# A change to a kernel

A Trainium2 kernel in Tile. Each change is traced through the code before it is run; then its result is given, and at the end why.

## The inputs

From the reference program:

~~~python
D_MODEL = 1024
BATCH = 1
SEQ = 1024
DEPTH = 1
ATTN_HEADS = 8
HEAD_DIM = 64
ATTN_WIDTH = ATTN_HEADS * HEAD_DIM
CONV_WIDTH = D_MODEL - ATTN_WIDTH
CONV_KERNEL = 31
D_FF = 2816
FFN_KERNEL = 3
BLOCK_Q = 128
IN_WIDTH = 3 * ATTN_WIDTH + 2 * CONV_WIDTH
EPS = 1e-6
kernel_name = "hybrid_stickbreak_conformer_convffn"
_drawn_inputs = setup_inputs
def setup_inputs(seed: int = 0) -> dict:
    key = jax.random.key(seed)
    ks = jax.random.split(key, 16)
    f32 = jnp.float32
    out_scale = (2.0 * DEPTH) ** -0.5
    def nrm(k, shape, s):
        return jax.random.normal(k, shape, f32) * s
    return {
        "x": jax.random.normal(ks[0], (BATCH, SEQ, D_MODEL), f32),
        "norm1_g": 1.0 + nrm(ks[1], (DEPTH, D_MODEL), 0.02),
        "w_in": nrm(ks[2], (DEPTH, D_MODEL, IN_WIDTH), D_MODEL ** -0.5),
        "q_norm_g": 1.0 + nrm(ks[3], (DEPTH, HEAD_DIM), 0.02),
        "k_norm_g": 1.0 + nrm(ks[4], (DEPTH, HEAD_DIM), 0.02),
        "conv_dw_w": nrm(ks[5], (DEPTH, CONV_KERNEL, CONV_WIDTH), CONV_KERNEL ** -0.5),
        "conv_dw_b": nrm(ks[6], (DEPTH, CONV_WIDTH), 0.01),
        "conv_ln_g": 1.0 + nrm(ks[7], (DEPTH, CONV_WIDTH), 0.02),
        "conv_ln_b": nrm(ks[8], (DEPTH, CONV_WIDTH), 0.01),
        "w_out": nrm(ks[9], (DEPTH, D_MODEL, D_MODEL), D_MODEL ** -0.5 * out_scale),
        "norm2_g": 1.0 + nrm(ks[10], (DEPTH, D_MODEL), 0.02),
        "w_up": nrm(ks[11], (DEPTH, D_MODEL, 2 * D_FF), D_MODEL ** -0.5),
        "ffn_dw_w": nrm(ks[12], (DEPTH, FFN_KERNEL, D_FF), FFN_KERNEL ** -0.5),
        "ffn_dw_b": nrm(ks[13], (DEPTH, D_FF), 0.01),
        "w_down": nrm(ks[14], (DEPTH, D_FF, D_MODEL), D_FF ** -0.5 * out_scale),
    }
def setup_inputs(seed=0):
    import zlib
    import numpy as np
    out = dict(_drawn_inputs(seed))
    spreads = {}
    factors = {'norm1_g': 5.309,
     'q_norm_g': 8.0,
     'k_norm_g': 8.0,
     'conv_dw_b': 8.0,
     'conv_ln_g': 22.666,
     'conv_ln_b': 46.503,
     'norm2_g': 5.506,
     'ffn_dw_b': 32.201}
    for name, (base, spread) in spreads.items():
        noise = np.random.default_rng([zlib.crc32(name.encode()), seed]).standard_normal(out[name].shape)
        drawn = base * np.exp(spread * noise) if base else spread * noise
        out[name] = __import__('jax').numpy.asarray(drawn.astype(out[name].dtype))
    for name, factor in factors.items():
        out[name] = (out[name] * factor).astype(out[name].dtype)
    return out
~~~

## The kernel

This version passes the check below. Parts that the changes do not touch are left out, as marked.

~~~python
from contextlib import ExitStack
import concourse.bass as bass
import concourse.tile as tile
from concourse import mybir
from concourse._compat import with_exitstack
from concourse.masks import make_identity
F32 = mybir.dt.float32
F32R = mybir.dt.float32r
BF16 = mybir.dt.bfloat16
AF = mybir.ActivationFunctionType
ALU = mybir.AluOpType
AX = mybir.AxisListType
PSUM = bass.MemoryType.PSUM
P = 128
S = 1024
D = 1024
NT = S // P
ND = D // P
H = 8
DH = 64
CW = 512
KC = 31
# ... lines 23 to 49 left out
        self.in_turn, self.given, self.taken = in_turn, {}, {}
        self.free = {name: [(0.0, i) for i in range(n)] for name, n in slots.items()}
        self.ops, self.tokens = [], []
    def token(self, name, free=False):
        t = Plan.Token(name)
        if name in self.in_turn and not free:
            t.turn = self.given.get(name, 0)
            self.given[name] = t.turn + 1
        self.tokens.append(t)
        return t
    def held(self, name, index):
        t = Plan.Token(name)
        t.index = index
# ... lines 63 to 65 left out
    def add(self, cost, *args):
        if not isinstance(cost, dict):
            cost, args = {cost: args[0]}, (lambda eng, f=args[1]: f(),) + args[2:]
        op = Plan.Op()
        op.cost, op.emit, op.key = cost, args[0], args[1]
        op.after = list(args[2]) if len(args) > 2 else []
        op.takes = list(args[3]) if len(args) > 3 else []
        op.end, op.engine, op.n, op.kb = None, None, len(self.ops), 512
        self.ops.append(op)
        return op
# ... lines 76 to 90 left out
        at = {e: busy.get(e, 0.0) for e in ("PE", "ACT", "DVE", "POOL", "SP")}
# ... lines 92 to 105 left out
        low = 0
# ... lines 107 to 176 left out
):
# ... lines 178 to 186 left out
    def f32(ap):
        return ap.bitcast(F32)
    cst = ctx.enter_context(tc.tile_pool(name="cst", bufs=1))
    ps_ctx = ExitStack()
    ps_ = ps_ctx.enter_context(tc.tile_pool(name="ps", bufs=1, space=PSUM, reuse_waits="tile"))
    def bank(token, shape, name, dt=F32):
        return ps_.tile(shape, dt, tag=f"{token.name}{token.index}", name=name)
    dram = ctx.enter_context(tc.tile_pool(name="dram", bufs=1, space=bass.MemoryType.DRAM))
    x_part = [dram.tile([P, D], F32, tag=f"xp{t}", name=f"x_part{t}") for t in range(NT)]
    conv_d = [dram.tile([P, 2, ND // 2, S // 2], F32, tag=f"conv{n}", name=f"conv_d{n}") for n in range(2)]
    x2_d = [dram.tile([P, D], F32, tag=f"x2{t}", name=f"x2_d{t}") for t in range(NT)]
    act_d = [dram.tile([P, S], F32, tag=f"act{f}", name=f"act_d{f}") for f in range(NF)]
    def const(shape, dt, name):
        return cst.tile(shape, dt, tag=name, name=name)
    const([P, 8], F32, "pad")
# ... lines 202 to 209 stand in the diff
    ident_r = const([P, P], F32R, "ident_r")
    nc.vector.tensor_copy(ident_r, made)
    ident = f32(ident_r)
    zero_b = const([P, P], BF16, "zero_b")
    nc.vector.memset(zero_b, 0.0)
# ... lines 215 to 220 left out
    at, n_rows = {}, 0
    for name, size in sizes:
        at[name] = n_rows
# ... lines 224 to 232 left out
        nc.gpsimd.tensor_scalar(dst, sums, scale, EPS, op0=ALU.mult, op1=ALU.add)
# ... lines 234 to 237 left out
    def mm3(ps, a_hi, a_lo, b_hi, b_lo, first, last):
        nc.tensor.matmul(ps, a_hi, b_hi, start=first, stop=False)
        nc.tensor.matmul(ps, a_hi, b_lo, start=False, stop=False)
        nc.tensor.matmul(ps, a_lo, b_hi, start=False, stop=last)
    HS = S // 2
    junk = const([P, DH], F32, "junk")
    qkv_ctx = ExitStack()
    qkvp = qkv_ctx.enter_context(tc.tile_pool(name="qkvp", bufs=1, reuse_waits="tile"))
# ... lines 246 to 254 left out
    hp0 = in_ctx.enter_context(tc.tile_pool(name="hp0", bufs=1, side="right", reuse_waits="tile"))
    hp = hp_ctx.enter_context(tc.tile_pool(name="hp", bufs=1, side="right", reuse_waits="tile"))
    cp = conv_ctx.enter_context(tc.tile_pool(name="cp", bufs=1, side="right", reuse_waits="tile"))
    n_whl, n_raw_of = [0], [0]
    def whl(shape, dt, name, index=None):
# ... lines 260 to 263 left out
    def raw(shape, dt, name, index=None):
# ... lines 265 to 268 left out
    def wide(token, shape, name, dt=F32):
# ... lines 270 to 274 left out
    for i in range(8):
        wp.tile([P, D], F32, tag=f"whl{i}", name=f"whl_first{i}")
    for i in range(4):
        convp.tile([P, S], F32, tag=f"co{i}", name=f"co_first{i}")
    for i in range(4):
        cp.tile([P, KC - 1 + S], F32, tag=f"pad{i}", name=f"pad_first{i}")
    def squares(token, name):
        return cp.tile([P, 512], F32, tag=f"squares{token.index}", name=name)
    h_hi, h_lo = [], []
# ... lines 284 to 296 stand in the diff
    def part_of(big_tile, i, words):
        return big_tile[:, i * words:(i + 1) * words]
    def in_order(start_at):
        last = {}
        for ins in nc.cur_bb.bb.instructions[start_at:]:
            if ins.engine in ORDERED:
                if ins.engine in last:
                    tc.add_manual_dep(ins, last[ins.engine].name, mybir.DependencyInfo(
# ... lines 305 to 308 left out
    for i in range(16):
        nc.tensor.matmul(idle, ident_b, zero_b.unsqueeze(1).to_broadcast([P, 4, P]), start=True, stop=True)
    done, big, nbs, ones_of, qkv = {}, {}, [None] * 4, [], {}
# ... lines 312 to 314 left out
        return op
    def norm_in(t, x, at_):
        xt = xs[t // 2][:, t % 2, :]
# ... lines 318 to 324 stand in the diff
        r.users += [c]
        h_ready[t] = []
        for i in range(2):
            s = plan.token("s")
            def turn(i=i, s=s):
                d["pt", i] = bank(s, [P, 4, P], f"hT{t}_{i}")
                for k in range(4):
                    nc.tensor.transpose(d["pt", i][:, k, :], xt[:, (4 * i + k) * P:(4 * i + k + 1) * P], ident)
# ... lines 333 to 335 left out
            e = add("DVE", 690, lambda i=i, where=where: nc.vector.tensor_tensor(
                h_lo[t // 4][where], d["pt", i], f32(h_hi[t // 4][where]), op=ALU.subtract), T(at_ + 1), [b])
# ... lines 338 to 341 left out
    def weights(name, srcs, shape, at_, key=None):
        d, room = {}, plan.token("wt")
        room.only = (2, 3) if name.startswith("glu") and key is not None else (0, 1)
# ... lines 345 to 349 left out
        def high():
            d["hi"], d["lo"] = [whl([P] + shape, F32R, f"{part}_{name}", r.index) for part, r in zip(("hi", "lo"), d["rooms"])]
            nc.scalar.copy(d["hi"], d["raw"])
        x = add("SP", 3500, load, T(at_ - LEAD_LOAD) if key is None else key, [], [room])
        a = add("ACT", 1060, high, T(at_ - LEAD_W), [x], d["rooms"])
        b = add({"DVE": 1300, "POOL": 2450}, lambda eng: (nc.vector if eng == "DVE" else nc.gpsimd).tensor_tensor(
            d["lo"], d["raw"], f32(d["hi"]), op=ALU.subtract), T(at_ - LEAD_W + 0.5), [a])
# ... lines 357 to 359 left out
    def project_weights(part, blk, at_, keys_=(None, None)):
# ... lines 361 to 367 left out
            d["sq"], d["rs"] = [small.tile([P, 8], F32, tag=f"{tag}8_{r.index}", name=f"{tag}_{name}") for tag in ("sq", "rs")]
# ... lines 369 to 381 left out
    def project(part, blk, ws, pairs, ats):
        done.setdefault((part, blk), [])
        for pair, at_ in zip(pairs, ats):
# ... lines 385 to 389 left out
                    def products(i=i, kk=kk, tok=tok, d=d, o=o, n=n, pair=pair):
                        if (part, blk) not in qkv:
                            qkv[part, blk] = qkvp.tile([P, NT, 256], F32, tag=f"{part}{blk}", name=f"{part}{blk}")
                        if i == kk == 0:
                            d["ps"] = bank(o, [P, 2, 256], f"{part}{blk}_{pair}")
                        w = ws[kk]
                        for k in range(4 * kk, 4 * kk + 4):
                            mm3(d["ps"][:, i, :], h_hi[n][:, k, tok], h_lo[n][:, k, tok], w["hi"][:, k % 4, :], w["lo"][:, k % 4, :],
                                k == 0, k == ND - 1)
# ... lines 399 to 403 left out
            def dst(d=d, pair=pair):
                return qkv[part, blk][:, 2 * pair:2 * pair + 2, :]
            if part == "v":
                a = add({"ACT": 590, "DVE": 690}, lambda eng, d=d, dst=dst: (nc.scalar.copy if eng == "ACT" else nc.vector.tensor_copy)(
                    dst(), d["ps"]), T(at_ + 6), [m])
                o.users += [a]
                done[part, blk] += [a]
                continue
            done[part, blk].append(normalized(f"{part}{blk}_{pair}", d, o, m, lambda dst=dst: dst().rearrange("p t c -> p (t c)"), at_ + 6))
    HALF = (KC - 1) // 2
    NE = HALF + HS
    conv_done, co, co_tokens = [], {}, [plan.token("wt", free=True) for c in range(3)]
# ... lines 416 to 425 stand in the diff
    def glu(c, ws, ats, conv_at, conv_to):
        nbt, d = plan.token("nb"), {}
        bodies = []
        def clear():
            d["pad"] = cp.tile([P, KC - 1 + S], F32, tag=f"pad{nbt.index}", name=f"cpad{c}").rearrange("p (e t) -> p e t", e=2)
            nc.gpsimd.memset(d["pad"][:, :, :HALF], 0.0)
        first = add("POOL", 150, clear, T(ats[0]), [], [nbt])
        for n, at_ in zip(range(2), ats):
            gate = None
            for j, part in enumerate("ba"):
                o, m = plan.token("o"), None
                e = {}
                for k in range(ND):
                    def products(k=k, part=part, o=o, e=e, n=n):
                        if k == 0:
                            e["ps"] = bank(o, [P, 512], f"glu_{part}{c}_{n}")
                        hi, lo = ws[part]["hi"], ws[part]["lo"]
                        mm3(e["ps"], hi[:, k, :], lo[:, k, :], h_hi[n][:, k, :], h_lo[n][:, k, :], k == 0, k == ND - 1)
# ... lines 444 to 456 left out
                    f = add("DVE", 690, lambda e=e, body=body, apart=apart: nc.vector.tensor_tensor(body(), apart(), body(), op=ALU.mult), T(at_ + 11), [m, gate])
                    bodies.append(f)
                o.users += [f]
        xsum, cacc, za, zb = [plan.token(name) for name in ("xsum", "cacc", "z", "z")]
        def both_sums(eng):
            d["xs"], d["c"] = scratch(xsum, NE), scratch(cacc, HS)
            (nc.gpsimd if eng == "POOL" else nc.vector).tensor_tensor(d["xs"], d["pad"][:, 0, :], d["pad"][:, 1, :], op=ALU.add)
        def key(i, of):
            return T(conv_at + (conv_to - conv_at) * i / of)
        last = add({"POOL": 1360, "DVE": 700}, both_sums, key(0, 1), bodies + norm_done + params_ready, [xsum, cacc])
# ... lines 467 to 497 left out
            last = add("POOL", 1310, lambda e=e: nc.gpsimd.tensor_tensor(d["c"], d["c"], e["t"], op=ALU.add), key(m, 16), [x, last])
# ... lines 499 to 507 left out
        e1 = add("DVE", 760, lambda: nc.vector.tensor_tensor(d["c"], d["c"], d["a"], op=ALU.subtract), key(1, 1), [last, a, b])
        e2 = add("DVE", 760, lambda: nc.vector.tensor_tensor(out_view()[:, 0, :], d["a"], out_view()[:, 0, :], op=ALU.add), key(1, 1), [first, b, e1])
        e3 = add("DVE", 760, lambda: nc.vector.tensor_tensor(out_view()[:, 1, :], d["c"], d["b"], op=ALU.subtract), key(1, 1), [e1, e2])
# ... lines 511 to 517 left out
    conv_normed, conv_stored = [], [[], []]
    def conv_norm(n, at_):
        half = slice(n * HS, (n + 1) * HS)
        d, normed = {}, []
        for t in range(4):
            s, r = plan.token("s"), plan.token("ln")
            def turn(t=t, s=s):
                d["pt", t] = bank(s, [P, 512], f"ln{n}_{t}")
                for c in range(4):
                    nc.tensor.transpose(d["pt", t][:, c * P:(c + 1) * P], co[c][:, n * HS + t * P:n * HS + (t + 1) * P], ident)
            def stats(t=t, r=r):
                st, d["mv", t], d["rs", t] = [small.tile([P, m], F32, tag=f"{tag}{r.index}", name=f"{tag}{n}_{t}") for tag, m in (("st", 6), ("mv", 2), ("lr", 1))]
# ... lines 530 to 536 stand in the diff
            b = add("DVE", 800, stats, k, [a], [r])
            c = add("POOL", 1450, lambda t=t: rstd(d["rs", t], d["mv", t][:, 1:2], 1.0), k, [b])
            f = add("DVE", 690, normal, k, [c] + conv_normed)
# ... lines 540 to 542 left out
        turned = []
        for c in range(4):
            s, r = plan.token("s"), plan.token("squares")
# ... lines 546 to 552 stand in the diff
            def dst(c=c):
                return co[c][:, half]
            def parts(c=c):
                return [d[part, c // 2][:, c % 2, :] for part in ("hi", "lo")]
            if c % 2 == 0:
                two = [plan.token("nb", free=True) for _ in range(2)]
                stores = []
            def high(c=c, parts=parts, dst=dst, two=two):
                if c % 2 == 0:
                    for part, token in zip(("hi", "lo"), two):
                        d[part, c // 2] = cp.tile([P, KC - 1 + S], F32R, tag=f"pad{token.index}", name=f"conv_{part}{n}_{c}")[:, :S].rearrange(
                            "p (c t) -> p c t", c=2)
                        nbs[token.index] = None
                nc.scalar.copy(parts()[0], dst())
# ... lines 567 to 570 left out
            m = add("POOL", 1310, lambda c=c, dst=dst: nc.gpsimd.tensor_tensor(dst(), dst(), d["gate", c], op=ALU.mult), k, [f])
# ... lines 572 to 575 left out
            e = add({"DVE": 690, "POOL": 1310}, lambda eng, parts=parts, dst=dst: (nc.vector if eng == "DVE" else nc.gpsimd).tensor_tensor(
                parts()[1], dst(), f32(parts()[0]), op=ALU.subtract), k, [h])
# ... lines 578 to 608 left out
        for which, cols, n in (("a", cols_a, n_rows), ("b", cols_b, KC * NC)):
# ... lines 610 to 612 left out
                nc.tensor.transpose(d["pt"][:, :n], rows[which][:n, :], ident[:n, :n])
            a = add("PE", 120, turn, T(30), [x], [s])
            b = add("DVE", 250, lambda cols=cols, n=n, d=d: nc.vector.tensor_copy(cols[:, :n], d["pt"][:, :n]), T(30), [a])
# ... lines 616 to 644 left out
    for part, blk, at_, pairs in (("k", 0, 124, (0, 1, 2, 3)), ("q", 0, 147, (0, 1, 2, 3)), ("v", 1, 170, (2, 3, 0, 1))):
# ... lines 646 to 649 left out
        tok = slice((t % 4) * P, (t % 4 + 1) * P)
        for k in range(ND):
            def products(k=k):
                if k == 0:
                    d["ps"] = bank(o, [P, 512], f"qk{t}")
                if "both" not in qkv:
                    qkv["both"] = both = qkvp.tile([P, NT, 512], F32, tag="qk1", name="qk1")
                    qkv["q", 1], qkv["k", 1] = both[:, :, :256], both[:, :, 256:]
                hi, lo = [w_qk[k // 2][part].rearrange("p k b c -> p k (b c)") for part in ("hi", "lo")]
                mm3(d["ps"], h_hi[t // 4][:, k, tok], h_lo[t // 4][:, k, tok], hi[:, k % 2, :], lo[:, k % 2, :], k == 0, k == ND - 1)
# ... lines 660 to 671 left out
        words = bank(one_token, [P, S // 2], "one")
# ... lines 673 to 681 left out
    def queries_keys(t):
        tok = slice((t % 4) * P, (t % 4 + 1) * P)
# ... lines 684 to 689 left out
            def products(k=k):
                if k == 0:
                    d["ps"] = bank(o, [P, 512], f"qk{t}")
                hi, lo = [w_qk[k // 2][part].rearrange("p k b c -> p k (b c)") for part in ("hi", "lo")]
                mm3(d["ps"], h_hi[0][:, k, tok], h_lo[0][:, k, tok], hi[:, k % 2, :], lo[:, k % 2, :], k == 0, k == ND - 1)
# ... lines 695 to 698 left out
        room = plan.token("squares")
        def square():
            d["sq"], d["rs"] = [small.tile([P, 8], F32, tag=f"{tag}8_{room.index}_", name=f"{tag}_qk{t}") for tag in ("sq", "rs")]
# ... lines 702 to 709 left out
        b = add("DVE", 620, lambda: nc.vector.tensor_reduce(d["sq"], d["squares"].rearrange("p (h d) -> p h d", d=DH), axis=AX.X, op=ALU.add),
                key(0.5), [a])
        c = add("POOL", 1900, lambda: rstd(d["rs"], d["sq"], 1.0 / DH), key(0.5), [b])
        e = add("DVE", 750, scale, key(0.5), [c])
        room.users += [b]
# ... lines 715 to 718 left out
    early, late = {}, {}
    base = 0.0
    def late_room():
# ... lines 722 to 727 stand in the diff
        return big[name]
    def unit(h):
        blk = h // 4
        ready = list(qk_done.values()) if blk else done["k", 0]
        kst, khl = plan.token("kst"), plan.token("khl") if h else plan.token("nb", free=True)
        stage = {}
        def staged():
            if h:
                stage["k"] = part_of(kept("keys"), 0, S)
# ... lines 737 to 740 left out
        def split_op(part, dst, e, key, after, token):
            d = {}
            def high(eng):
                d["t"] = dst().rearrange("p (t a d) -> p t a d", a=2, d=DH)
                d["src"] = qkv[part, blk][:, :, (h % 4) * DH:(h % 4 + 1) * DH]
                if eng == "ACT":
                    nc.scalar.copy(d["t"][:, :, e, :], d["src"])
                else:
                    nc.gpsimd.tensor_scalar(d["t"][:, :, e, :], d["src"], 1.0, 0.0, op0=ALU.mult, op1=ALU.add)
            def low():
                nc.gpsimd.tensor_tensor(d["t"][:, :, 1 - e, :], d["src"], f32(d["t"][:, :, e, :]), op=ALU.subtract)
# ... lines 752 to 755 left out
        for i in range(2):
# ... lines 757 to 761 left out
                    nc.tensor.transpose(d["pt"][:, j * P:(j + 1) * P], keys[:, (4 * i + j) * P:(4 * i + j + 1) * P], ident_r)
            def out_of(eng, i=i, d=d):
                copy = nc.scalar.copy if eng == "ACT" else nc.vector.tensor_copy
# ... lines 765 to 770 left out
        vst = plan.token("vst")
        v2 = split_op("v", lambda: part_of(kept("rest"), vst.index, S), h % 2, base - 1.5, k2 + done["v", blk] + second_used, vst)
        if not blk:
            early["v"], early["all"] = v2, v2 + k2
        return kst, k_ready, vst, v2
    for h, half in [(h, half) for h in range(H) for half in range(2)]:
        blk, c0, e = h // 4, (h % 4) * DH, h % 2
        mine = slice(c0, c0 + DH)
        if half == 0:
            kst, k_ready, vst, v2 = unit(h)
# ... lines 781 to 787 stand in the diff
        def turn(d=d, h=h, half=half, s=s):
            d["pt"] = bank(s, [P, 512], f"qT{h}_{half}")
            for i in range(4):
                nc.tensor.transpose(d["pt"][:, i * P:(i + 1) * P], d["twice"][:, i, :, :].rearrange("p a d -> p (a d)"), ident)
        def q_high(d=d, room=room):
            d["ql"], d["qh"] = part_of(kept("rest"), 4 + room.index, 512), part_of(kept("keys"), 6 + room.index, 512)
# ... lines 794 to 799 stand in the diff
        q_ready = add("DVE", 740, q_low, base - 2.4, [b])
        qd.users += [x, a]
        s.users += [b, q_ready]
        if not blk:
            early["all"] = early["all"] + [x]
        q = d
        i = base
        for g in (2 * half, 2 * half + 1):
            ws = []
            for u in range(2):
# ... lines 810 to 844 left out
                def scan(d=d, o=o, w=w):
                    nb = d["nb"]
                    rev = nb[:, S - 1:o - 1:-1] if o else nb[:, S - 1::-1]
                    nc.vector.tensor_tensor_scan(rev, rev, ones_of[0][:, :w], 0.0, op0=ALU.mult, op1=ALU.add)
                def times(d=d, o=o, w=w):
                    nc.gpsimd.tensor_tensor(d["wt"][:, :w], d["wt"][:, :w], d["nb"][:, o + 1:S + 1], op=ALU.mult)
                a = add("DVE", 130 + 2.1 * w, scan, i - AHEAD_SCAN + 0.3 * u, ones)
                b = add("POOL", 310 + 1.5 * w, times, i - AHEAD_SCAN + 0.3 * u, [a] + twos)
                nbt.users += [b]
                ws.append((b, d, wtt))
            last = None
# ... lines 856 to 896 stand in the diff
                vst.users += [last]
                for _, _, wtt in ws:
# ... lines 899 to 910 stand in the diff
            i += 0.4 * (g + 1)
        base = i
    C0, C1 = CONV_FROM, CONV_TO
    w_conv, halves, ys, wd = {}, {}, {}, {}
    w_ready, m_made = [], []
    def w_out_rows(k):
        room = plan.token("whl")
        def load():
            if not wd:
                for part, pool in (("hh0", hp0), ("hl0", hp)):
                    wd[part] = pool.tile([P, 4 * S], F32R, tag=part, name=f"w_{part}")
# ... lines 922 to 926 left out
        b = add("DVE", 1300, lambda: nc.vector.tensor_tensor(w_conv[k][1], wd[k], f32(w_conv[k][0]), op=ALU.subtract), C0 + W_SHIFT + 0.1 * k, [a])
        room.users += [x, a, b]
        w_ready.append(b)
    def conv_half(n, k0, k1):
        def key(x):
            return k0 + (k1 - k0) * x
        for t in range(4 * n, 4 * n + 4):
# ... lines 934 to 948 left out
            for nn in range(2):
                o, r, m = plan.token("o"), plan.token("squares"), None
                cols = slice(nn * 512, (nn + 1) * 512)
                for kk in range(4):
                    def products(nn=nn, kk=kk, t=t, d=d, cols=cols, o=o):
                        if kk == 0:
                            d["ps", nn] = bank(o, [P, 512], f"op{t}_{nn}")
                        mm3(d["ps", nn], d["m"][:, 0, kk, :], d["m"][:, 1, kk, :], w_conv[kk][0][:, cols], w_conv[kk][1][:, cols], kk == 0, kk == 3)
# ... lines 957 to 963 left out
                c = add("ACT", 600, out_of, k(nn / 2 + 0.5), [m], [r])
                f = add("POOL", 1290, summed, k(nn / 2 + 0.5), [c, xl])
# ... lines 966 to 969 left out
            xr.users += [st]
    for k in range(4):
        w_out_rows(k)
# ... lines 973 to 985 stand in the diff
            nc.scalar.copy(w_attn[k][0], d["raw"])
        key = WA_FROM + 0.2 * k
        x = add("SP", 4000, load, key - 0.5, early["all"], [room])
        a = add("ACT", 1060, high, key, [x], rooms)
        b = add("DVE", 1300, lambda: nc.vector.tensor_tensor(w_attn[k][1], d["raw"], f32(w_attn[k][0]), op=ALU.subtract), key, [a])
        room.users += [x, a, b]
    def new_block(names, pool, tag):
        t = pool.tile([P, 2 * len(names), 4, HS], F32R, tag=tag, name=f"b{names[0]}")
# ... lines 994 to 1002 left out
    psz, pso = [ps_ctx.enter_context(tc.tile_pool(name=f"ps_{n}", bufs=b, space=PSUM, reuse_waits="tile"))
# ... lines 1004 to 1013 left out
    plan = Plan({"z": 4, "o": 2, "xt": 3, "h2": 2, "v": 2, "m": 2, "t": 1, "small": 4}, in_turn=("xt", "h2", "v", "m", "t"))
    add = plan.add
# ... lines 1016 to 1018 left out
        g2.append(op.tile([P, D], F32, tag="h2", name="g2_row", bufs=2))
        nc.sync.dma_start(g2[0], norm2_g[0].rearrange("(o d) -> o d", o=1).to_broadcast([P, D]))
    def gain_copy(i):
        g2.append(psz.tile([P, 512], F32, tag="z", name=f"g2_{i}"))
# ... lines 1023 to 1029 left out
    def tokens(t, key):
        hr, r = [plan.token(name) for name in ("h2", "small")]
        xr, mr = plan.token("xt"), plan.token("m")
        d = {}
        tok = slice(t * P, (t + 1) * P)
        where = (slice(None), slice(None), slice(t % 4 * P, (t % 4 + 1) * P))
        def load():
            d["x"] = op.tile([P, D], F32, tag="xt", name=f"x2_{t}", bufs=3)
            nc.sync.dma_start(d["x"], x_part[t])
# ... lines 1039 to 1058 stand in the diff
            o.users += [f]
            adds.append(f)
        st = add("SP", 3000, lambda: nc.sync.dma_start(x2_d[t], d["x"]), key, adds)
        xr.users += [st]
        def square():
            d["sq"], d["rs"] = [small.tile([P, 1], F32, tag=f"{tag}{r.index}", name=f"{tag}2_{t}") for tag in ("sq", "rs")]
            d["h"] = op.tile([P, D], F32, tag="h2", name=f"h2_{t}", bufs=2)
            nc.scalar.activation(d["h"], d["x"], AF.Square, accum_out=d["sq"])
# ... lines 1067 to 1069 left out
        for nn in range(2):
            cols = slice(nn * 512, (nn + 1) * 512)
            z = plan.token("z")
            f = add("DVE", 690, lambda nn=nn, cols=cols: nc.vector.scalar_tensor_tensor(
                d["h"][:, cols], d["x"][:, cols], d["rs"], g2[1 + nn], op0=ALU.mult, op1=ALU.mult), key + 0.5, [f] + g2_ready)
            r.users += [f]
            xr.users += [f]
            def turn(nn=nn):
                d["b", nn] = psz.tile([P, 4, P], F32, tag="z", name=f"h2T{t}_{nn}")
# ... lines 1079 to 1088 left out
        def both(name, src, after, lows, raw=None):
            a = add("ACT", 600, lambda: nc.scalar.copy(B[name][0][where], src()), key, after)
            e = add(lows, lambda eng: (nc.vector if eng == "DVE" else nc.gpsimd).tensor_tensor(
                B[name][1][where], (raw or src)(), f32(B[name][0][where]), op=sub), key, [a] + (copies if raw else []))
# ... lines 1093 to 1106 left out
        vr, copies, before = raws["ready", t - 4]
# ... lines 1108 to 1113 left out
        d1 = add("DVE", 690, lambda: nc.vector.tensor_tensor(d["t1"], d["b", 0], d["t1"], op=sub), key, [c3] + before)
        d2 = add("DVE", 690, lambda: nc.vector.tensor_tensor(d["t2"], d["b", 1], d["t1"], op=sub), key, [d1, m2])
# ... lines 1116 to 1176 left out
            def high():
                t = (op.tile([P, 2, 4, P], F32R, tag="m", name=f"a{name}_0", bufs=1) if name == "22" else
                     whl([P, 2, 4, P], F32R, f"a{name}_0"))
                A[name] = (t[:, 0], t[:, 1])
                nc.scalar.copy(A[name][0], src(of))
# ... lines 1182 to 1204 left out
    def up(f, A):
        def product(a, b):
            ps = (pso.tile([P, 512], F32, tag="bank", name=f"u{f}_{a}") if a in ("11", "12") else
                  psz.tile([P, 512], F32, tag="z", name=f"u{f}_{a}"))
            (ah, al), (bh, bl) = A[a], B[b]
            for k in range(4):
# ... lines 1211 to 1217 stand in the diff
        tt(g0, product("12", "21"), v0, op=ALU.add)
        tt(g1, product("S2", "T2"), v0, op=ALU.add)
        tt(v0, product("S3", "T3"), g1, op=ALU.add)
        p5 = product("S1", "T1")
        tt(g1, p5, g1, op=ALU.add)
        tt(v1, p5, v0, op=ALU.add)
        tt(g1, product("S4", "22"), g1, op=ALU.add)
        tt(v0, product("22", "T4"), v0, op=ALU.add)
        nc.scalar.activation(y, g, AF.Identity, scale=par("fw", (KF - 1) * NF + f), bias=par("fb", f))
        for j in range(1, KF):
            nc.vector.scalar_tensor_tensor(y[:, j:], g[:, :S - j], par("fw", (KF - 1 - j) * NF + f), y[:, j:],
                                           op0=ALU.mult, op1=ALU.add)
# ... lines 1230 to 1236 stand in the diff
        up(f, A)
        if f + 1 < NF:
            A = sums_up(f + 1, raw_next)
    raw_slots = [None] * 2 + [(op, "xt", 3)] * 3 + [(op, "v", 2)] * 2 + [(op, "m", 1)]
# ... lines 1241 to 1305 left out
    sums = hp0.tile([P, 4, D], F32, tag="hh0", name="c_1")
    sums = {c: [sums[:, 2 * i + k // 2, k % 2 * HS:(k % 2 + 1) * HS] for k in range(4)] for i, c in enumerate(("11", "21"))}
# ... lines 1308 to 1310 left out
    hp_ctx.close()
    up_ctx = ExitStack()
    dn = up_ctx.enter_context(tc.tile_pool(name="dn", bufs=1, side="right", reuse_waits="tile"))
# ... lines 1314 to 1320 stand in the diff
    for name in ("11", "21", "12", "22"):
        for s in range(4):
            nc.sync.dma_start(sums[name][s], block(x2_d, name, s))
    banks = {}
    for i in range(len(PAIRS)):
        for n, name in enumerate(using):
# ... lines 1327 to 1332 left out
            for s in range(4):
                tok = slice(s * P, (s + 1) * P)
                if begins:
                    banks[which, s] = psz.tile([P, HS], F32, tag="z", name=f"dn{i}_{name}_{s}")
                ps = banks[which, s]
                for j, ((ah, al), (bh, bl)) in enumerate(parts):
                    first, last = begins and j == 0, j == len(parts) - 1
# ... lines 1340 to 1375 left out
~~~

## The check

Each version is built for the chip and then run in the instruction-level simulator with its race detector on. The run must end, and the outputs must be finite and agree with the reference within bounds. A version can fail by a data race, a semaphore race, a deadlock, NaN or inf, wrong values, a read of memory that it has not written, or a refusal by the build. The simulator fills memory that was never written with NaN and refuses most reads of bytes that still belong to an earlier tile. Tile gives a tile its slot at its first write; tiles of one tag take their slots in the order in which the code first writes them, while other ready work may be reordered; a deadlock over slots is found when the kernel is built.

## Change 1, to the kernel above

~~~diff
--- before.py
+++ after.py
@@ -202,8 +202,11 @@
     small = ctx.enter_context(tc.tile_pool(name="small", bufs=1))
     mix_ctx = ExitStack()
     mixp = mix_ctx.enter_context(tc.tile_pool(name="mixp", bufs=1, reuse_waits="tile"))
-    attn_out = mixp.tile([P, ND // 2, S], F32, tag="attn_out", name="attn_out")
-    made = attn_out[:, 1, :P]
+    attn = [mixp.tile([P, 3, S], F32, tag="attn", name="attn"), mixp.tile([P, S], F32, tag="attn_2", name="attn_first")]
+    ROWS = (0, 1, 3, 2)
+    def attn_row(c):
+        return attn[1] if c == 2 else attn[0][:, ROWS.index(c), :]
+    made = attn_row(1)[:, :P]
     make_identity(nc, made)
     ident_b = const([P, P], BF16, "ident_b")
     nc.vector.tensor_copy(ident_b, made)
@@ -284,13 +287,13 @@
     for n in range(2):
         h_hi.append((hp if n else hp0).tile([P, ND, HS], F32R, tag=f"hh{n}", name=f"h_hi{n}"))
         h_lo.append(hp.tile([P, ND, HS], F32R, tag=f"hl{n}", name=f"h_lo{n}"))
-    g1, sums_b = attn_out[:, 0, :], attn_out[:, 3, S - P:]
+    g1, sums_b = attn_row(0), attn_row(3)[:, S - P:]
     nc.scalar.dma_start(g1, norm1_g.to_broadcast([P, D]))
     warm = const([P, 1], F32, "warm")
     nc.scalar.activation(warm, expo[:, :1], AF.Sigmoid)
-    plan = Plan({"s": 3, "z": 2, "o": 3, "nb": 4, "wt": 5, "tl": 2, "th": 2, "khl": 1, "kst": 2, "vst": 2, "q": 2,
+    plan = Plan({"s": 3, "z": 2, "o": 3, "nb": 4, "wt": 5, "tl": 2, "th": 2, "tld": 1, "thd": 1, "khl": 1, "kst": 2, "vst": 2, "q": 2,
                  "qd": 2, "squares": 1, "whl": 8, "pair": 2, "norm": 4, "xsum": 2, "cacc": 2, "term": 3, "ln": 4, "rs8": 4},
-                in_turn=("nb", "wt", "th", "tl", "kst", "vst", "q", "qd"))
+                in_turn=("nb", "wt", "th", "tl", "thd", "tld", "kst", "vst", "q", "qd"))
     add = plan.add
     def T(us):
         return (us - FIRST_STAGE) / 8.0
@@ -318,7 +321,7 @@
         d, r = {}, plan.token("norm")
         def square():
             d["sq"], d["rs"] = [small.tile([P, 1], F32, tag=f"{tag}{r.index}", name=f"{tag}{t}") for tag in ("sq", "rs")]
-            nc.scalar.activation(attn_out[:, 1 + t % 2, :], xt, AF.Square, accum_out=d["sq"])
+            nc.scalar.activation(attn_row(1 + t % 2), xt, AF.Square, accum_out=d["sq"])
         a = add("ACT", 1300, square, T(at_), [x], [r])
         b = add("POOL", 1450, lambda: rstd(d["rs"], d["sq"], 1.0 / D), T(at_), [a])
         c = add("DVE", 1290, lambda: nc.vector.scalar_tensor_tensor(xt, xt, d["rs"], g1, op0=ALU.mult, op1=ALU.mult), T(at_), [b])
@@ -416,10 +419,12 @@
     for c in range(3):
         co_tokens[c].only = (2 + c,)
     co3_tokens = [plan.held("tl", i) for i in range(2)]
-    z_scratch = {"xsum": 0, "cacc": 2 * NE, "term": 2 * NE + 2 * HS}
+    z_scratch = {"xsum": 0, "cacc": 2 * NE}
     def scratch(token, words):
-        at_ = z_scratch[token.name] + token.index * words
-        return attn_out.rearrange("p c t -> p (c t)")[:, at_:at_ + words]
+        if token.name == "term" and token.index:
+            return part_of(attn[1], token.index - 1, words)
+        at_ = z_scratch[token.name] + token.index * words if token.name != "term" else 2 * NE + 2 * HS
+        return attn[0].rearrange("p c t -> p (c t)")[:, at_:at_ + words]
     def glu_weights(c, at_, key=None):
         return {part: weights(f"glu_{part}{c}", [w_in_k[:, :, base + c * P:base + (c + 1) * P]], [ND, P], at_ + i, key)
                 for i, (part, base) in enumerate((("b", 3 * 512 + CW), ("a", 3 * 512)))}
@@ -530,7 +535,7 @@
                 nc.vector.bn_stats(st, d["pt", t])
                 nc.vector.bn_aggr(d["mv", t], st)
             def normal(t=t):
-                nc.vector.tensor_scalar(attn_out[:, t // 2, t % 2 * 512:(t % 2 + 1) * 512], d["pt", t], d["mv", t][:, 0:1], d["rs", t],
+                nc.vector.tensor_scalar(attn[0][:, t // 2, t % 2 * 512:(t % 2 + 1) * 512], d["pt", t], d["mv", t][:, 0:1], d["rs", t],
                                         op0=ALU.subtract, op1=ALU.mult)
             k = T(at_ + t)
             a = add("PE", 440, turn, k, conv_done, [s])
@@ -546,7 +551,7 @@
             def turn(c=c, s=s):
                 d["pt", c] = bank(s, [P, 512], f"lnT{n}_{c}")
                 for t in range(4):
-                    nc.tensor.transpose(d["pt", c][:, t * P:(t + 1) * P], attn_out[:, t // 2, t % 2 * 512 + c * P:t % 2 * 512 + (c + 1) * P], ident)
+                    nc.tensor.transpose(d["pt", c][:, t * P:(t + 1) * P], attn[0][:, t // 2, t % 2 * 512 + c * P:t % 2 * 512 + (c + 1) * P], ident)
             def gate(c=c, r=r):
                 d["gate", c] = squares(r, f"gate{n}_{c}")
                 nc.scalar.activation(d["gate", c], d["pt", c], AF.Sigmoid, scale=par("lg", c), bias=par("lb", c))
@@ -722,6 +727,17 @@
         if not late:
             late["t"] = qkvp.tile([P, NT, 256], F32, tag="v0", name="late").rearrange("p t c -> p (t c)")
         return late["t"]
+    cleared, on_diagonal = {}, [[], []]
+    def diagonal(blk, name):
+        return part_of(cleared["room", blk], name == "tld", 512)
+    def clear(blk, after, key):
+        def zeros():
+            cleared["room", blk] = (qkvp.tile([P, 2 * D], F32R, tag="k0", name="diagonal_1") if blk else
+                                    mixp.tile([P, S], F32R, tag="attn_2", name="diagonal_0"))
+            for name in ("thd", "tld"):
+                nc.scalar.copy(diagonal(blk, name)[:, :P], zero_b)
+        cleared[blk] = add("ACT", 500, zeros, key, after)
+    clear(0, conv_done, -4.0)
     def kept(name):
         if name not in big:
             big[name] = hp.tile([P, 4 * S], F32R, tag={"keys": "hh1", "rest": "hl1"}[name], name=name)
@@ -781,7 +797,7 @@
         qd, room, s, d = plan.token("qd"), plan.token("q"), plan.token("s"), {}
         def double(d=d, qd=qd, mine=mine, blk=blk, half=half):
             src = qkv["q", blk][:, 4 * half:4 * half + 4, mine]
-            spare = late_room()[:, :S] if blk else attn_out[:, 3, :]
+            spare = late_room()[:, :S] if blk else attn_row(3)
             d["twice"] = part_of(spare, qd.index, 512).rearrange("p (t a d) -> p t a d", a=2, d=DH)
             for a in range(2):
                 nc.sync.dma_start(d["twice"][:, :, a, :], src)
@@ -794,6 +810,8 @@
             nc.scalar.activation(d["qh"], d["pt"], AF.Identity, scale=qgain)
         def q_low(d=d):
             nc.vector.scalar_tensor_tensor(d["ql"], d["pt"], qgain, f32(d["qh"]), op0=ALU.mult, op1=ALU.subtract)
+        if blk not in cleared:
+            clear(blk, early["all"], base - 4.0)
         x = add("SP", 4000, double, base - 4.0, (list(qk_done.values()) if not half else []) + early["v"] if blk else done["q", 0] + conv_done, [qd])
         a = add("PE", 440, turn, base - 2.4, [x] + second_used, [s])
         b = add("ACT", 710, q_high, base - 2.4, [a] + second_used, [room])
@@ -856,41 +874,52 @@
             if g % 2 == 0:
                 po, pd = plan.token("o"), {}
             for sp in range(g + 1):
-                s, th, tl, d = plan.token("s"), plan.token("th"), plan.token("tl"), {}
-                def turned(d=d, g=g, sp=sp, ws=ws, h=h, pd=pd, po=po, s=s):
+                diag = sp == g
+                s, th, tl, d = plan.token("s"), plan.token("thd" if diag else "th"), plan.token("tld" if diag else "tl"), {}
+                def turned(d=d, g=g, sp=sp, ws=ws, h=h, pd=pd, po=po, s=s, diag=diag):
                     if g % 2 == 0 and sp == 0:
                         pd["po"] = bank(po, [P, 2, 256], f"po{h}_{g}")
                     d["pt"] = pt = bank(s, [P, 2, 256], f"wT{h}_{g}_{sp}")
                     for j in range(2):
                         sb = 2 * sp + j
                         for u in range(2):
-                            dst = pt[:, j, u * P:(u + 1) * P]
-                            if sb > 2 * g + u:
-                                nc.tensor.matmul(dst, zero_b, ident_b, start=True, stop=True)
-                            else:
-                                nc.tensor.transpose(dst, ws[u][1]["wt"][:, sb * P:(sb + 1) * P], ident)
-                def high(eng, d=d, th=th):
-                    d["th"] = part_of(big["rest"], 6 + th.index, 512).rearrange("p (j t) -> p j t", j=2)
-                    (nc.scalar.copy if eng == "ACT" else nc.vector.tensor_copy)(d["th"], d["pt"])
-                def low(d=d, h=h, g=g, sp=sp, tl=tl):
+                            if sb <= 2 * g + u:
+                                nc.tensor.transpose(pt[:, 1 - j if diag else j, u * P:(u + 1) * P], ws[u][1]["wt"][:, sb * P:(sb + 1) * P], ident)
+                def made(part):
+                    return part.rearrange("p j t -> p (j t)")[:, P:]
+                def high(eng, d=d, th=th, diag=diag, blk=blk, made=made):
+                    d["th"] = (diagonal(blk, "thd") if diag else part_of(big["rest"], 6 + th.index, 512)).rearrange("p (j t) -> p j t", j=2)
+                    copy = nc.scalar.copy if eng == "ACT" else nc.vector.tensor_copy
+                    if diag:
+                        copy(made(d["th"]), made(d["pt"]))
+                    else:
+                        copy(d["th"], d["pt"])
+                def low(d=d, tl=tl, diag=diag, blk=blk, made=made):
+                    if diag:
+                        d["tl"] = diagonal(blk, "tld").rearrange("p (j t) -> p j t", j=2)
+                        nc.vector.tensor_tensor(made(d["tl"]), made(d["pt"]), f32(made(d["th"])), op=ALU.subtract)
+                        return
                     if "tl" not in big:
                         big["tl"] = convp.tile([P, 2, 2, 256], F32R, tag="co3", name="tl")
                     d["tl"] = big["tl"][:, tl.index]
                     nc.vector.tensor_tensor(d["tl"], d["pt"], f32(d["th"]), op=ALU.subtract)
-                def products(d=d, g=g, sp=sp, pd=pd, vst=vst):
+                def products(d=d, g=g, sp=sp, pd=pd, vst=vst, diag=diag):
                     for j in range(2):
                         sb = 2 * sp + j
                         vs = part_of(big["rest"], vst.index, S)[:, sb * P:(sb + 1) * P]
-                        nc.tensor.matmul(pd["po"][:, g % 2, :], vs, d["th"][:, j, :], start=sb == 0, stop=False)
-                        nc.tensor.matmul(pd["po"][:, g % 2, :], vs, d["tl"][:, j, :], start=False, stop=sb == 2 * g + 1)
+                        for part in ("th", "tl"):
+                            nc.tensor.matmul(pd["po"][:, g % 2, :], vs, d[part][:, 1 - j if diag else j, :], start=sb == 0 and part == "th",
+                                             stop=sb == 2 * g + 1 and part == "tl")
                 k = i + 0.15 * sp
                 takes_po = g % 2 == 0 and sp == 0
-                a = add("PE", 435, turned, k, [ws[0][0], ws[1][0]] + ([] if takes_po else [po_taken]), [s] + ([po] if takes_po else []))
+                a = add("PE", 330 if diag else 435, turned, k, [ws[0][0], ws[1][0]] + ([] if takes_po else [po_taken]), [s] + ([po] if takes_po else []))
                 if takes_po:
                     po_taken = a
-                b = add({"ACT": 600, "DVE": 690}, high, k, [a], [th])
-                c = add("DVE", 680, low, k, [b], [tl])
+                b = add({"ACT": 490, "DVE": 555} if diag else {"ACT": 600, "DVE": 690}, high, k, [a, cleared[blk]], [th])
+                c = add("DVE", 550 if diag else 680, low, k, [b], [tl])
+                on_diagonal[blk] += [b, c]
                 last = add("PE", 480, products, k, [c] + v2 + ([last] if last else []))
+                on_diagonal[blk].append(last)
                 s.users += [b, c]
                 th.users += [last, c]
                 tl.users += [last]
@@ -899,12 +928,16 @@
                     wtt.users += [a]
             if g % 2:
                 pa, pb = slice(e * DH, (e + 1) * DH), slice((1 - e) * DH, (2 - e) * DH)
-                dst = attn_out[pa, h // 2, half * 512:(half + 1) * 512]
-                def copied(dst=dst, pd=pd, pb=pb):
-                    nc.scalar.copy(dst, pd["po"].rearrange("p a t -> p (a t)")[pb, :])
+                def dst(h=h, half=half, pa=pa):
+                    return attn_row(h // 2)[pa, half * 512:(half + 1) * 512]
+                def copied(dst=dst, pd=pd, pb=pb, h=h):
+                    if h == 4 and len(attn) < 3:
+                        attn.append(True)
+                        attn[1] = mixp.tile([P, S], F32, tag="attn_2", name="attn_last")
+                    nc.scalar.copy(dst(), pd["po"].rearrange("p a t -> p (a t)")[pb, :])
                 def summed(dst=dst, pd=pd, pa=pa):
-                    nc.vector.tensor_tensor(dst, pd["po"].rearrange("p a t -> p (a t)")[pa, :], dst, op=ALU.add)
-                a = add("ACT", 580, copied, i + 0.3, [last, prev_last] + conv_normed)
+                    nc.vector.tensor_tensor(dst(), pd["po"].rearrange("p a t -> p (a t)")[pa, :], dst(), op=ALU.add)
+                a = add("ACT", 580, copied, i + 0.3, [last, prev_last] + conv_normed + (on_diagonal[0] if blk else []))
                 b = add("DVE", 690, summed, i + 0.3, [a])
                 po.users += [a, b]
             prev_last = last
@@ -973,13 +1006,16 @@
     for n in range(2):
         conv_half(n, C0 + n * (C1 - C0) / 2, C0 + (n + 1) * (C1 - C0) / 2)
     B, w_attn = {}, {}
-    def pair_tile(room, name):
-        return qkvp.tile([P, 2, D], F32R, tag=("k0", "q0")[room.index], name=name)
+    pairs = []
+    def one_of_pair(room):
+        if not pairs:
+            pairs.append(qkvp.tile([P, 2, D], F32, tag="q0", name="rawo"))
+        return pairs[0][:, room.index, :]
     def w_attn_rows(k):
         room, rooms = plan.token("pair"), [plan.token("whl") for _ in range(2)]
         d = {}
         def load():
-            d["raw"] = f32(pair_tile(room, f"rawo{k}"))[:, 0, :]
+            d["raw"] = one_of_pair(room)
             nc.sync.dma_start(d["raw"], w_out[k * P:(k + 1) * P, :])
         def high():
             w_attn[k] = [whl([P, D], F32R, f"{part}o{k}", r.index) for part, r in zip(("hi", "lo"), rooms)]
@@ -1039,20 +1075,23 @@
         def m_high():
             d["m"] = (op.tile([P, 2, 4, P], F32R, tag="m", name=f"m{t}", bufs=1) if mr.index else
                       raw([P, 2, 4, P], F32R, f"m{t}", 0))
-            nc.scalar.copy(d["m"][:, 0], attn_out[:, :, tok])
+            nc.scalar.copy(d["m"][:, 0, 3], attn[1][:, tok])
         xl = add("SP", 4000, load, key - 2, [], [xr])
         adds = []
-        a = add("ACT", 600, m_high, key, [], [mr])
-        b = add({"DVE": 700, "POOL": 1330}, lambda eng: (nc.vector if eng == "DVE" else nc.gpsimd).tensor_tensor(
-            d["m"][:, 1], attn_out[:, :, tok], f32(d["m"][:, 0]), op=ALU.subtract), key, [a])
+        a = add("ACT", 250, m_high, key, [], [mr])
+        b = [add({"DVE": 260, "POOL": 460}, lambda eng: (nc.vector if eng == "DVE" else nc.gpsimd).tensor_tensor(
+            d["m"][:, 1, 3], attn[1][:, tok], f32(d["m"][:, 0, 3]), op=ALU.subtract), key, [a])]
+        a = add("ACT", 480, lambda: nc.scalar.copy(d["m"][:, 0, :3], attn[0][:, :, tok]), key, [a])
+        b += [add({"DVE": 560, "POOL": 1000}, lambda eng: (nc.vector if eng == "DVE" else nc.gpsimd).tensor_tensor(
+            d["m"][:, 1, :3], attn[0][:, :, tok], f32(d["m"][:, 0, :3]), op=ALU.subtract), key, [a])]
         for nn in range(2):
             o = plan.token("o")
             cols = slice(nn * 512, (nn + 1) * 512)
             def products(nn=nn, cols=cols):
                 d["ps", nn] = pso.tile([P, 512], F32, tag="bank", name=f"opa{t}_{nn}")
                 for kk in range(4):
-                    mm3(d["ps", nn], d["m"][:, 0, kk, :], d["m"][:, 1, kk, :], w_attn[kk][0][:, cols], w_attn[kk][1][:, cols], kk == 0, kk == 3)
-            m = add("PE", 2730, products, key, [b], [o])
+                    mm3(d["ps", nn], d["m"][:, 0, kk, :], d["m"][:, 1, kk, :], w_attn[ROWS[kk]][0][:, cols], w_attn[ROWS[kk]][1][:, cols], kk == 0, kk == 3)
+            m = add("PE", 2730, products, key, b, [o])
             ops_done.append(m)
             f = add("DVE", 690, lambda nn=nn, cols=cols: nc.vector.tensor_tensor(d["x"][:, cols], d["ps", nn], d["x"][:, cols], op=ALU.add), key, [m, xl])
             mr.users += [m]
@@ -1211,7 +1250,7 @@
                 mm3(ps, ah[:, k, :], al[:, k, :], bh[:, k, :], bl[:, k, :], k == 0, k == 3)
             return ps
         tt = nc.vector.tensor_tensor
-        g, v = gv[:, f % 2, :], gv[:, 2 + f % 2, :]
+        g, v = gv[f % 2], gv[2 + f % 2]
         y = op.tile([P, S], F32, tag="h2", name=f"y{f}", bufs=2)
         g0, g1, v0, v1 = g[:, :HS], g[:, HS:], v[:, :HS], v[:, HS:]
         nc.scalar.copy(v0, product("11", "11"))
@@ -1230,7 +1269,8 @@
         nc.scalar.activation(y, y, AF.Silu)
         tt(y, v, y, op=ALU.mult)
         nc.sync.dma_start(act_d[f], y)
-    gv = mixp.tile([P, 4, S], F32, tag="attn_out", name="gv")
+    gv = mixp.tile([P, 3, S], F32, tag="attn", name="gv")
+    gv = [gv[:, k, :] for k in range(3)] + [mixp.tile([P, S], F32, tag="attn_2", name="gv_3")]
     for f in range(NF):
         if f + 1 < NF:
             raw_next = load_up(f + 1)
@@ -1314,7 +1354,7 @@
     def quarters(tiles):
         return [t[:, k * HS:(k + 1) * HS] for t in tiles for k in range(2)]
     sums["12"] = quarters([op.tile([P, D], F32, tag="h2", name=f"c12_{k}", bufs=2) for k in range(2)])
-    sums["22"] = quarters([gv[:, k, :] for k in (0, 2)])
+    sums["22"] = quarters([gv[0], gv[2]])
     def block(src, name, s):
         t = s + 4 * (name[0] == "2")
         return src[t][:, HS:] if name[1] == "2" else src[t][:, :HS]
~~~

### Trace

1. Hunks, in order.
   - `attn_out` [P,4,S] becomes `attn[0]` [P,3,S] (tag "attn") and `attn[1]` [P,S] (tag "attn_2"), through `attn_row`.
   - `g1`, `sums_b` and the square dump are renamed; plan names "tld" and "thd" get one slot each.
   - `scratch` places term 0 in `attn[0]` and terms 1 and 2 in `attn[1]`.
   - `conv_norm` uses rows of `attn[0]`.
   - `clear` and `diagonal`: new tiles in "attn_2" and then in "k0", with zeroed blocks.
   - Doubled queries use `attn_row(3)`; `clear(1)` is added.
   - The diagonal weight block is stored with j swapped, and 384 of 512 columns are copied.
   - `copied` re-creates `attn[1]` at head 4.
   - `rawo` is one tile in tag "q0".
   - m is split into rows 0..2 and row 3.
   - `gv` becomes a list of four views.

2. Row mapping. `ROWS = (0, 1, 3, 2)`: c=0 gives index 0, c=1 gives 1, c=3 gives `ROWS.index(3)` = 2, and c=2 gives the separate tile. In `tokens`, slots 0..2 of m hold rows 0, 1, 3 and slot 3 holds row 2. The weights are `w_attn[ROWS[kk]]`, so 0, 1, 3, 2. Each product pairs the right row with the right weight.

3. Scratch bounds. NE = 15 + 512 = 527. xsum takes words 0..1054, cacc 1054..2078, and term 0 starts at 2*527 + 1024 = 2078. A term is added into `d["c"]`, which has HS = 512 words, so term 0 ends at 2590, below 3072. Terms 1 and 2 are words 0..512 and 512..1024 of `attn[1]`, exactly its size. Does term 0 hit `sums_b`? That is words 2944..3072 of `attn[0]`, so the ranges are disjoint. Does it hit `g1` or the square dump? `both_sums` waits for `norm_done + params_ready`.

4. Tag "attn_2" in order: attn_first, diagonal_0, attn_last, gv_3. attn_first is written by the square dumps of odd t and by terms 1 and 2. diagonal_0 is first written in `zeros`, added with `after = conv_done`. Could an attn_first access come later? The term products feed the chain `last`, which feeds e1, then e2 and e3 of the conv outputs. The appends to `conv_done` are unprinted, but `double` and `conv_norm` take the same list as the end of the convolution. `conv_norm` writes `attn[0][:, t // 2, ...]` with t // 2 in 0 and 1 only. Nothing printed reaches attn_first later.

5. The diagonal layout, g=0, sp=0. j=0: sb=0 satisfies `sb <= 2 * g + u` for u=0 and 1, written at position 1-j = 1, columns 256..512. j=1: sb=1 passes only for u=1, written at position 0, columns 128..256. Columns 0..128 of the bank are unwritten. Are they read? `made` takes `[:, P:]`, 128..512, in `high` and both operands of `low`, so no. At g=3, sp=3, sb is 6 and 7 against bounds 6 and 7: same pattern. For sp=1 under g=3, sb is 2 and 3, below 6, so all four transposes run and the full copy is valid.

6. What fills columns 0..128 of th and tl? `nc.scalar.copy(diagonal(blk, name)[:, :P], zero_b)` for both names, bf16 zeros into F32R. `diagonal` slices 512 words at 0 or 512, the boolean serving as index. `high` waits for `cleared[blk]`, and `low` follows b. `products` reads `d[part][:, 1 - j if diag else j, :]`: j=0 from position 1 and j=1 from position 0, where the first 128 columns are zero. That matches the masked block previously made by the zero matmul. The accumulation start is at sb=0 with th and the stop at the last tl, each once.

7. Reuse of thd. There is one slot, taken in turn. `th.users += [last, c]` and `tl.users += [last]` hold it until the products are done. The next diagonal only ever writes 128..512, so the zeros survive. Does the single slot form a cycle? The sp=g group is last in its g, its products wait on earlier groups of th, and those do not wait on thd. No circle appears.

8. `big["tl"]` now first appears at g=1 rather than g=0; it is created on demand, with tl tokens held by co3 as before. `big["rest"]` is created by `q_high` and v2 before any product reads it.

9. diagonal_1: 2*D = 2048 words in tag "k0", whose first tile is NT*256 = 2048 words. It waits for `early["all"]`, the v2 and k2 of head 3 only, plus doubles. Might heads 0..2 still read k0? v2 of a head waits on that head's k2, and vst is handed out in turn, so v2 of head 3 follows v2 of head 2 and its k2. Closed. The former k0 user, rawo, moved to "q0": [P,2,D] is 2048 words and fits; each room is a disjoint half, and reuse is held by `room.users += [x, a, b]`.

10. attn_last. At h == 4, `copied` appends to `attn` and makes the tile, after `on_diagonal[0]`, which holds every b, c and products of blocks 0..3, complete when head 4 is added. So diagonal_0 has no later access. Could head 5 copy first, into attn_first? Its products and key come four units later, and its `prev_last` follows head 4's final products; head 4's copies are ready earlier with smaller keys. The Plan chooser is left out, so this stays a small doubt. `dst()` is evaluated at emission, so `summed` sees the new tile. Even heads write partitions 0..63 and odd heads 64..127, so all of attn_last is written before `m_high` reads it.

11. Names. The inner `def made` rebinds the identity view, whose printed uses are immediate and earlier. `pairs = []` comes after the loop variable `pairs`; the projections take it as an argument. The lambda defaults carry blk, diag and made.

12. `gv`: `gv[f % 2]` and `gv[2 + f % 2]` select four separate [P,S] views. `quarters([gv[0], gv[2]])` takes the same two rows as before, so nothing lies outside the views. Both tiles have the size of their tags, and attn_first plus `attn[0]` total the old 4*S words, so space does not grow.

13. m: the row-3 slot and the row 0..2 slots are written by separate ACT copies, each followed by its subtraction. The products wait on the list b, which covers both. Legality: ACT and DVE read PSUM; POOL touches only SBUF here.

14. Forecast. No certain fault was found. The riskiest access is the matmul read of columns 0..128 of the diagonal tiles, closed by the two copies from `zero_b` in `zeros` and `[a, cleared[blk]]`. Next is the re-creation of "attn_2" at head 4, closed by `on_diagonal[0]`. The version should pass.

Verdict before the run: it passes the check (chance of passing: 86 in 100).

### Result

The version passed the check. It also gave the right result on a Trainium2 chip.

## Why change 1 passed

A near version deadlocked:

~~~text
DeadlockException: Deadlock detected!
Tile rawo3_4868 (needed by I-4869, InstDMACopy from kernel.py::1016) is waiting for a slot of tag 'q0' of pool 'qkvp' (bufs=1); all of that tag's slots are held by rawo1_4699.
Tile rawo0_4697 (needed by I-4698, InstDMACopy from kernel.py::1016) is waiting for a slot of tag 'k0' of pool 'qkvp' (bufs=1); all of that tag's slots are held by diagonal_1_3449.
Tile z7_6_0_4752 (needed by I-4753, InstMatmult from kernel.py::842) is waiting for a slot of tag 'z0' of pool 'ps' (bufs=1); all of that tag's slots are held by z7_5_0_4710.
If the tiles on a line above must be live at the same time, raise bufs= for their tag or give some of them another tag.
[cut]
~~~

From that version to this one:

~~~diff
--- before.py
+++ after.py
@@ -1007,11 +1007,14 @@
         conv_half(n, C0 + n * (C1 - C0) / 2, C0 + (n + 1) * (C1 - C0) / 2)
     B, w_attn = {}, {}
-    def pair_tile(room, name):
-        return qkvp.tile([P, 2, D], F32R, tag=("k0", "q0")[room.index], name=name)
+    pairs = []
+    def one_of_pair(room):
+        if not pairs:
+            pairs.append(qkvp.tile([P, 2, D], F32, tag="q0", name="rawo"))
+        return pairs[0][:, room.index, :]
     def w_attn_rows(k):
         room, rooms = plan.token("pair"), [plan.token("whl") for _ in range(2)]
         d = {}
         def load():
-            d["raw"] = f32(pair_tile(room, f"rawo{k}"))[:, 0, :]
+            d["raw"] = one_of_pair(room)
             nc.sync.dma_start(d["raw"], w_out[k * P:(k + 1) * P, :])
         def high():
~~~

The most fragile place is the reuse of tag "k0". `diagonal_1` now occupies it for heads 4 to 7, and `clear(1)` takes it after `early["all"]`. It is freed only after the last diagonal group of head 7.

In the near version, `tag=("k0", "q0")[room.index]` sent the raw weight tiles of room 0, rawo0 among them, to that same one-slot tag. Their loads waited only on `early["all"]` and a "pair" token, and neither knows of `diagonal_1`. The message says so: rawo0 waits for 'k0', held by `diagonal_1_3449`, while `z7_6_0` of head 7 still waits for a bank held by `z7_5_0`. The load therefore waits for the end of head 7, and head 7 likely waits behind the ordered work that needs that load; the cut message does not print the whole circle.

Here `pairs.append(qkvp.tile([P, 2, D], F32, tag="q0", name="rawo"))` makes one tile of 2*1024 = 2048 words, the size of the tag's block-0 query tile (NT*256 = 2048). Its earlier tenant, the queries of block 0, is read by the doubles of heads 0 to 3, and `early["all"]` ends with those of head 3. No raw load needs "k0". The two rooms are disjoint halves, and `room.users += [x, a, b]` guards their reuse. The deciding rule, one slot per tag with bufs=1 until its holder is released, comes from the message.

The trace in hindsight. The forecast was right. Step 9 decided it, but only in part: it noticed rawo on "q0" and the `room.users` guard, yet never asked what a raw load would wait for behind `diagonal_1`, nor who held "q0" before. Step 9 is only half true where it says "The former k0 user, rawo, moved to "q0"": room 0 was in "k0" and room 1 was already in "q0". Step 10 is false where it says "blocks 0..3": `on_diagonal[0]` holds the operations of block 0, which is heads 0 to 3, and `blk = h // 4` gives only blocks 0 and 1; its conclusion stands. The other recounted figures hold: term 0 ends at 2590, `sums_b` starts at 2944, and a head advances the key by 4.0. Step 9's turn order of vst, step 4's membership of `conv_done` and step 10's Plan chooser rested on left-out lines. The pass settles step 10's doubt for the schedule as built.

To carry over. When a change gives a one-slot tag a new long-lived tile, list every tile of that tag that the code first writes after it and check that its planned place comes after the new tile's last use, not merely after the older tenant's.
